# A change to a kernel

A Trainium2 kernel in Tile for eight cores. Each change is traced through the code before it is run; then its result is given, and at the end why.

## The inputs

From the reference program:

~~~python
D_MODEL = 1024
BATCH = 1
SEQ = 1024
DEPTH = 1
GRID_W = 64
CTX_LEN = 256
N_MOD = 6
MLSTM_HEADS = 4
MLSTM_DQK = 128
MLSTM_DV = 256
MLSTM_CHUNK = 64
CONV_K = 5
DIFF_HEADS = 8
DIFF_HEAD_DIM = 64
Q_BLOCK = 128
ROPE_BASE = 10000.0
ROPE_AXIS_DIM = DIFF_HEAD_DIM // 2
ROPE_FREQS = ROPE_AXIS_DIM // 2
FFN_HIDDEN = -(-8 * D_MODEL // (3 * 256)) * 256
M_QK_W = MLSTM_HEADS * MLSTM_DQK
M_V_W = MLSTM_HEADS * MLSTM_DV
M_GATES = 4 * MLSTM_HEADS
DA_W = DIFF_HEADS * 2 * DIFF_HEAD_DIM
IN_SIZES = (M_QK_W, M_QK_W, M_V_W, M_V_W, M_GATES, DA_W, DA_W, DA_W, D_MODEL, D_MODEL)
IN_WIDTH = sum(IN_SIZES)
IN_SPLIT_POINTS = tuple(int(s) for s in np.cumsum(IN_SIZES)[:-1])
kernel_name = 'hybrid_mlstm_diffattn_dit_block'
_drawn_inputs = setup_float32
def setup_float32(seed: int = 0) -> dict:
    key = jax.random.key(0)
    ks = jax.random.split(key, 32)
    def nrm(k, shape, s):
        return jax.random.normal(k, shape, jnp.float32) * s
    fg_base = jnp.linspace(3.0, 6.0, MLSTM_HEADS, dtype=jnp.float32)[None, :]
    b_gate = jnp.concatenate([
        nrm(ks[9], (DEPTH, MLSTM_HEADS), 0.1),
        fg_base + nrm(ks[10], (DEPTH, MLSTM_HEADS), 0.1),
        nrm(ks[11], (DEPTH, MLSTM_HEADS), 0.1),
        fg_base + nrm(ks[12], (DEPTH, MLSTM_HEADS), 0.1)], axis=-1)
    return {
        'x': nrm(ks[0], (BATCH, SEQ, D_MODEL), 1.0),
        'c': nrm(ks[1], (BATCH, D_MODEL), 1.0),
        'ctx': nrm(ks[2], (BATCH, CTX_LEN, D_MODEL), 1.0),
        'c_ctx': nrm(ks[3], (D_MODEL,), 1.0),
        'w_mod': nrm(ks[4], (DEPTH, D_MODEL, N_MOD * D_MODEL), D_MODEL ** -0.5),
        'b_mod': nrm(ks[5], (DEPTH, N_MOD * D_MODEL), 0.02),
        'norm1': 1.0 + nrm(ks[6], (DEPTH, D_MODEL), 0.02),
        'norm2': 1.0 + nrm(ks[7], (DEPTH, D_MODEL), 0.02),
        'w_in': nrm(ks[8], (DEPTH, D_MODEL, IN_WIDTH), D_MODEL ** -0.5),
        'b_gate': b_gate,
        'conv_w': nrm(ks[13], (DEPTH, CONV_K, 2 * M_QK_W), CONV_K ** -0.5),
        'conv_b': nrm(ks[14], (DEPTH, 2 * M_QK_W), 0.02),
        'mlstm_norm': 1.0 + nrm(ks[15], (DEPTH, M_V_W), 0.02),
        'q_norm': 1.0 + nrm(ks[16], (DEPTH, DIFF_HEAD_DIM), 0.02),
        'k_norm': 1.0 + nrm(ks[17], (DEPTH, DIFF_HEAD_DIM), 0.02),
        'lam_vecs': nrm(ks[18], (DEPTH, 4, DIFF_HEAD_DIM), 0.1),
        'diff_norm': 1.0 + nrm(ks[19], (DEPTH, 2 * DIFF_HEAD_DIM), 0.02),
        'w_branch_a': nrm(ks[20], (DEPTH, M_V_W, D_MODEL), M_V_W ** -0.5),
        'w_branch_b': nrm(ks[21], (DEPTH, DA_W, D_MODEL), DA_W ** -0.5),
        'w_out': nrm(ks[22], (DEPTH, D_MODEL, D_MODEL), D_MODEL ** -0.5),
        'w_ffn_in': nrm(ks[23], (DEPTH, D_MODEL, 2 * FFN_HIDDEN), D_MODEL ** -0.5),
        'w_ffn_out': nrm(ks[24], (DEPTH, FFN_HIDDEN, D_MODEL), FFN_HIDDEN ** -0.5),
    }
def setup_float32(seed=0):
    import zlib
    import numpy as np
    out = dict(_drawn_inputs(seed))
    spreads = {}
    factors = {'norm1': 8.0,
     'norm2': 11.518,
     'conv_b': 200.0,
     'mlstm_norm': 94.022,
     'q_norm': 8.0,
     'k_norm': 8.0,
     'diff_norm': 80.003}
    for name, (base, spread) in spreads.items():
        noise = np.random.default_rng([zlib.crc32(name.encode()), seed]).standard_normal(out[name].shape)
        drawn = base * np.exp(spread * noise) if base else spread * noise
        out[name] = jnp.asarray(drawn.astype(out[name].dtype))
    for name, factor in factors.items():
        out[name] = (out[name] * factor).astype(out[name].dtype)
    return out
def setup_inputs():
    return {k: jnp.asarray(v).astype(jnp.bfloat16) for k, v in setup_float32(0).items()}
~~~

## The kernel

This version passes the check below. Parts that the changes do not touch are left out, as marked.

~~~python
import contextlib
import math
import ml_dtypes
import numpy as np
import concourse.bass as bass
from concourse import mybir
BF = mybir.dt.bfloat16
F32 = mybir.dt.float32
F16 = mybir.dt.float16
AF = mybir.ActivationFunctionType
ALU = mybir.AluOpType
AX = mybir.AxisListType
GROUPS = [list(range(8))]
EPS = 1e-6
DBG = None
def input_shard_spec():
    r = ("core_a", "core_b", "hbm")
    return {"c": (None, r), "c_ctx": (r,), "w_mod": (None, r, None)}
def _bf(a):
    return np.ascontiguousarray(np.asarray(a, np.float32).astype(ml_dtypes.bfloat16))
def _consts():
    d = np.arange(128)
# ... lines 23 to 49 left out
def kernel(tc, ins, outs):
    nc = tc.nc
    V, S, T, P, Y = nc.vector, nc.scalar, nc.tensor, nc.gpsimd, nc.sync
    def dump(name, ap):
        if DBG is not None:
            t = nc.dram_tensor("dbg_" + name, list(ap.shape), ap.dtype)
            nc.sync.dma_start(out=t[:], in_=ap)
            DBG.append(name)
# ... lines 58 to 69 left out
    ):
        turn = [0]
        def ps(shape, dt=F32, tag="a", name=None):
            if tag == "a3":
                tag = "aac"[turn[0] % 3]
                turn[0] += 1
            return pp.tile(shape, dt, tag=tag, bufs={"a": 2, "b": 2, "c": 1, "acc": 3}[tag], name=name or tag)
        def w8(pool, n, shape, name):
            return pool.tile(shape, BF, tag="w", bufs=n, name=name)
        cb = cp.tile([128, 1536], BF, name="cb")
        cf = cp.tile([128, 512], F32, name="cf")
        selt = cp.tile([42, 10, 128], BF, name="selt")
# ... lines 82 to 87 left out
        ident16 = cp.tile([128, 128], F16, name="ident16")
        tri = [cf[:, 128:256], cf[:, 256:384]]
        onesf = cf[:, 384:512]
        epsb = cp.tile([128, 6], F32, name="epsb")
        modT = kp.tile([128, 16, 2], F32, name="modT")
        modT2 = kp.tile([128, 32], F32, name="modT2")
        g2bc = kp.tile([128, 1024], F32, name="g2bc")
        vec1 = kp.tile([128, 56], F32, name="vec1")
        vec2 = kp.tile([128, 18], F32, name="vec2")
        vecr1 = kp.tile([56, 128], BF, name="vecr1")
        vecr2 = kp.tile([18, 128], BF, name="vecr2")
        A = kp.tile([128, 16], F32, name="A")
        A2 = kp.tile([128, 8], F32, name="A2")
        lamt = kp.tile([128, 4], F32, name="lamt")
        hcb = kp.tile([128, 1], F32, name="hcb")
        mn8 = kp.tile([128, 1], F32, name="mn8")
        xoT = kp.tile([128, 8, 128], BF, name="xoT")
        gmsg = kp.tile([128, 8, 3, 128], F16, name="gmsg")
        gall = kp.tile([128, 8, 3, 128], F16, name="gall")
        hAmsg = kp.tile([128, 8, 128], BF, name="hAmsg")
        hBmsg = kp.tile([128, 8, 128], BF, name="hBmsg")
        hAall = kp.tile([128, 8, 128], BF, name="hAall")
        hBall = kp.tile([128, 8, 128], BF, name="hBall")
        def exchange(dst, src, name, ns=None, **pat):
            with tc.collective(replica_groups=GROUPS, shared_outs=[dst], sems=1, stream=name) as cc:
                (recv,) = cc.sems
                inc = cc.remote_dma_broadcast_einops(dst, src, remote_sem=recv, **pat)
                kw = {} if ns is None else {"expected_ns": ns}
                cc.wait_inc(recv, inc, acquire=[dst], **kw)
        def after(dma, *srcs):
            for src in srcs:
                tc.add_manual_dep(dma.ins, src.ins.name,
                                  mybir.DependencyInfo(mybir.DependencyClass.Sync, mybir.DependencyReason.DATA),
                                  reason="keep the queues free for the exchange")
            return dma
        def act_set(name):
            return tc.keep_in_program_order(nc.scalar.preload_act_table_set(name))
        A2A = dict(rearrange="R p S f -> S p R f")
        AG = dict(repeat="R p f -> S p R f")
# ... lines 127 to 130 left out
        ):
            qaug = [mp.tile([128, 1024], F16, name="q1aug"), mp.tile([128, 1024], F16, name="q2aug")]
            kaug = [mp.tile([128, 1280], F16, name="k1aug"), mp.tile([128, 1280], F16, name="k2aug")]
            VV = mp.tile([128, 10, 2, 130], BF, name="VV")
            g16 = mp.tile([128, 10, 16], F32, name="g16")
            qT = mp.tile([128, 1024], F16, name="qT")
            kT = mp.tile([128, 1280], F16, name="kT")
            ktok = mp.tile([128, 10, 128], F16, name="ktok")
            chunks = [(0, 512), (512, 512), (1024, 256)]
            with tc.sbuf_pool(name="pa", bufs=1) as pa:
                xnT = pa.tile([128, 8, 1280], F16, name="xnT")
                Wt = pa.tile([128, 6, 8, 128], BF, name="Wt")
                Wv = pa.tile([128, 8, 272], BF, name="Wv")
                wma = pa.tile([128, 2048], BF, tag="wma", bufs=1, name="wma")
                wmb = pa.tile([128, 4096], BF, name="wmb")
                xall = pa.tile([128, 10, 1024], BF, tag="big", bufs=1, name="xall")
                cs = mp.tile([128, 2048], F16, tag="cs", bufs=1, name="cs")
                ct = pa.tile([128, 2], BF, name="ct")
                sc = pa.tile([128, 2], F16, name="sc")
                lamr = mp.tile([128, 256], BF, name="lamr")
                bg = pa.tile([128, 16], BF, name="bg")
                diag = pa.tile([128, 5, 128], F16, name="diag")
# ... lines 153 to 162 left out
                def x_load(t):
                    return Y.dma_start(out=xall[:, t:t + 2, :], in_=xv[:, t:t + 2, :] if t < 8 else cv)
# ... lines 165 to 168 left out
                sg = pa.tile([128, 2], F32, name="sg")
# ... lines 170 to 173 left out
                def mod_part(wm, nj, ni, name):
                    mine = pa.tile([128, nj * ni], F32, name="mine_" + name)
                    gat = mp.tile([128, 8, nj * ni], F32, name="gat_" + name)
                    pm = ps([128, nj * ni], tag="b", name="pm")
                    for j in range(nj):
                        T.matmul(pm[:, j * ni:(j + 1) * ni], wm[:, j * 128:(j + 1) * 128], sc[:, 0:ni],
                                 start=True, stop=True)
                    cpy = V.tensor_copy(mine[:], pm[:])
                    exchange(gat[:], mine[:], "mod_" + name, None, **AG)
                    return gat, cpy
                gat, mine_a = mod_part(wma, 16, 2, "a")
                qkb = pa.tile([128, 2568], F16, tag="wma", bufs=1, name="qkb")
# ... lines 186 to 209 left out
                ssq = pa.tile([128, 10], F32, name="ssq")
                rst = pa.tile([128, 10], F32, name="rst")
# ... lines 212 to 215 left out
                for n_ in (4, 4, 2):
                    dt_ = pa.tile([128, 4, 128], F16, tag="sq", bufs=2, name="dx")
                    dx += [dt_[:, u, :] for u in range(n_)]
                def square(t, eng):
                    if eng is S:
                        junk = pa.tile([128, 1024], BF, tag="junk", bufs=1, name="junk")
                        S.activation(out=junk[:], in_=xt[t], func=AF.Square, accum_out=ssq[:, t:t + 1])
                    else:
                        junk = pa.tile([128, 1024], BF, tag="junk2", bufs=1, name="junk2")
                        eng.scalar_tensor_tensor(junk[:], xt[t], 1.0, xt[t], op0=ALU.mult, op1=ALU.mult, accum_out=ssq[:, t:t + 1])
                def rstd(t0):
                    S.activation(out=rst[:, t0:t0 + 2], in_=ssq[:, t0:t0 + 2], func=AF.Ln, scale=1.0 / 1024, bias=epsb[:, 5:6])
                    S.activation(out=rst[:, t0:t0 + 2], in_=rst[:, t0:t0 + 2], func=AF.Exp, scale=-0.5)
                def diagonal(t0):
                    for t in (t0, t0 + 1):
                        V.tensor_scalar_mul(dx[t], ident16[:], rst[:, t:t + 1])
                pxs = {}
                def px_mm(c0, cn):
                    for k in range(8):
                        px = ps([128, 512], tag=("a3", "acc")[k % 2], name="px")
                        for u in range(cn // 128):
                            t = c0 // 128 + u
                            T.matmul(px[:, u * 128:(u + 1) * 128], xt[t][:, k * 128:(k + 1) * 128], dx[t], start=True, stop=True)
                        pxs[k] = px
                        yield k
                def px_out(c0, cn, k, eng):
                    i = 0 if c0 < 1024 else 1
                    o_ = xnT[:, k, c0:c0 + cn]
                    if eng is S:
                        S.activation(out=o_, in_=pxs[k][:, 0:cn], func=AF.Identity,
                                     scale=A[:, i * 8 + k:i * 8 + k + 1], bias=mv[:, i, k:k + 1])
                    else:
                        V.tensor_scalar(o_, pxs[k][:, 0:cn], A[:, i * 8 + k:i * 8 + k + 1], mv[:, i, k:k + 1],
                                        op0=ALU.mult, op1=ALU.add)
                def transposed(c0, cn, extra):
                    for k in px_mm(c0, cn):
                        px_out(c0, cn, k, (V, S)[k % 2 if k < 6 or cn > 256 else 1])
                        for fn, *args in extra.get(k, ()):
                            fn(*args)
                def vd_tile(t, tag="a3"):
                    p_ = ps([128, 272], tag=tag, name="pvd")
                    for k in range(8):
                        T.matmul(p_[:], xnT[:, k, t * 128:(t + 1) * 128], Wv[:, k, :], start=(k == 0), stop=(k == 7))
                    S.copy(VV[:, t, :, 0:128], p_[:, 0:256].rearrange("p (a b) -> p a b", a=2))
                    S.copy(g16[:, t, :], p_[:, 256:272])
# ... lines 261 to 286 left out
                def w_slice(dst, base):
                    after(Y.dma_start(out=dst, in_=wv_[:, :, bass.ds(pid * 128 + base, 128)]), gate)
# ... lines 289 to 304 left out
                xo = pa.tile([128, 1024], BF, tag="junk2", bufs=1, name="xo")
                after(Y.dma_start(out=xo[:], in_=x_in[bass.ds(pid * 128, 128), :]), gate)
                def proj_fm(sl, c0, cn, name, tag="a3"):
                    p_ = ps([128, 512], tag=tag, name=name)
                    for k in range(8):
                        T.matmul(p_[:, 0:cn], Wt[:, sl, k, :], xnT[:, k, c0:c0 + cn], start=(k == 0), stop=(k == 7))
                    return p_
                roff = [2, 514, 1030]
                def pqk(n):
                    (c0, cn), ro = chunks[n], roff[n]
                    p_ = proj_fm(0, c0, cn, "pqk", "b")
                    S.copy(qkraw[:, ro:ro + cn], p_[:, 0:cn])
# ... lines 317 to 335 left out
                def dq_proj(isk, n):
                    c0, cn = chunks[n]
                    p_ = proj_fm(1 + isk, c0, cn, "pdq", "a3")
                    qg = pa.tile([128, 512], F16, tag="qg", bufs=2, name="qg")
                    if isk:
                        S.activation(out=qg[:, 0:cn], in_=p_[:, 0:cn], func=AF.Identity, scale=vec2[:, 16:17])
                    else:
                        V.tensor_scalar_mul(qg[:, 0:cn], p_[:, 0:cn], vec2[:, 15:16])
                    sq = pa.tile([128, 512], BF, tag="sq", bufs=2, name="sq")
                    S.activation(out=sq[:, 0:cn], in_=p_[:, 0:cn], func=AF.Square)
                    qks[isk, n] = qg, sq
                def dq_rope(isk, n):
# ... lines 348 to 351 left out
                    rq = pa.tile([128, 512], F32, tag="ftmp", bufs=4, name="rq")
# ... lines 353 to 356 left out
                    if c0 < 1024:
                        pr = ps([128, 512], tag="acc", name="pr")
                        T.matmul(pr[:, 0:cn], rot, qg[:, 0:cn], start=True, stop=True)
                        t1 = pa.tile([128, 512], F32, tag="ftmp", bufs=4, name="t1")
                        t2 = pa.tile([128, 512], F32, tag="ftmp", bufs=4, name="t2")
# ... lines 362 to 369 left out
                def xo_mm():
                    po = ps([128, 8, 128], BF, tag="b", name="po")
                    for k in range(8):
                        T.transpose(po[:, k, :], xo[:, k * 128:(k + 1) * 128], ident)
                    S.copy(xoT[:], po[:])
                def mod_rest():
                    box["gat2"] = mod_part(wmb, 32, 1, "b")[0]
                mx = mp.tile([128, 2, 8, 3], F32, name="mx")
                ya = mp.tile([128, 8, 128], F16, name="ya")
                mneg = mp.tile([128, 2, 8], F32, name="mneg")
                mnb = mp.tile([128, 2, 8], BF, name="mnb")
                NB1 = 36
                units = [(4 * g + t, j, hd) for g in range(2) for j in range(3) for t in range(4) for hd in range(2)]
                def max_units(us, tag):
                    for t, j, hd in us:
                        c0, cn = chunks[j]
                        p_ = ps([128, 512], tag=tag, name="pS")
                        T.matmul(p_[:, 0:cn], qaug[hd][:, t * 128:(t + 1) * 128], kaug[hd][:, c0:c0 + cn],
                                 start=True, stop=True)
                        V.tensor_reduce(mx[:, hd, t, j:j + 1], p_[:, 0:cn], axis=AX.X, op=ALU.max)
                def max_done(g):
                    V.tensor_reduce(mneg[:, :, 4 * g:4 * g + 4], mx[:, :, 4 * g:4 * g + 4, :], axis=AX.X, op=ALU.max)
                    V.tensor_scalar_mul(mnb[:, :, 4 * g:4 * g + 4], mneg[:, :, 4 * g:4 * g + 4], -1.0)
                def max_rows(g, tag):
                    for hd in range(2):
                        r = (64, 0)[hd]
                        p_ = ps([128, 512], tag=tag, name="pmx")
                        for u in range(4):
                            T.matmul(p_[r:r + 1, u * 128:(u + 1) * 128], mnb[:, hd, 4 * g + u:4 * g + u + 1], ident,
                                     start=True, stop=True)
                        S.mul(qaug[hd][r:r + 1, g * 512:(g + 1) * 512], p_[r:r + 1, :], 1.0 / 64)
                hh = pid // 2
                def ktok_mm(t):
                    if t % 5 == 0:
                        box["k"] = ps([128, 5, 128], F16, tag="b", name="pk")
                    T.transpose(box["k"][:, t % 5, :], kT[:, t * 128:(t + 1) * 128], ident16[:])
                    if t % 5 == 4:
                        S.copy(ktok[:, t - 4:t + 1, :], box["k"][:])
                def ga_mm(j, c0, k, evac=True):
                    if k == 0:
                        box["g"] = ps([128, 512], tag="a3", name="pga")
                    T.matmul(box["g"][:], Wt[:, 3 + j, k, :], xnT[:, k, c0:c0 + 512], start=(k == 0), stop=(k == 7))
                    if k == 7 and evac:
                        ga_out(j, c0)
                def ga_out(j, c0):
                    gdst = gmsg[:, c0 // 128:c0 // 128 + 4, j, :]
                    S.activation(out=gdst, in_=box["g"][:].rearrange("p (a b) -> p a b", a=4), func=AF.Tanh, scale=0.5)
                    if j == 0:
                        V.tensor_scalar(gdst, gdst, 1.0, mn8[:], op0=ALU.add, op1=ALU.mult)
                def ga_raw(j, c0, ks):
                    for k in ks:
                        ga_mm(j, c0, k, False)
                    if 7 in ks:
                        S.copy(gmsg[:, c0 // 128:c0 // 128 + 4, j, :], box["g"][:].rearrange("p (a b) -> p a b", a=4))
                IG = mp.tile([128, 2, 10], F32, name="IG")
                LF = mp.tile([128, 2, 10], F32, name="LF")
                fx = mp.tile([128, 2, 10], F32, name="fx")
                ab = mp.tile([128, 2, 10], F32, name="ab")
                bcs = mp.tile([128, 2, 10], F32, name="bcs")
                a_ = mp.tile([128, 2, 10], F32, name="a_")
                bL = mp.tile([1, 2, 10], F32, name="bL")
                aT = mp.tile([10, 2, 128], F32, name="aT")
                Gm = [mp.tile([10, 128], F32, name=f"G{d}") for d in range(2)]
                gL = mp.tile([1, 2, 10], F32, name="gL")
                mr = mp.tile([1, 2, 11], F32, name="mr")
                mrow = mp.tile([1, 4, 10], F32, name="mrow")
                bc = mp.tile([128, 4, 10], F32, name="bc")
                pcs = mp.tile([10, 2], F32, name="pcs")
                pcl = mp.tile([10, 2], F32, name="pcl")
                Mrow = [mp.tile([10, 128], F32, name=f"M{d}") for d in range(2)]
                Mhl = [mp.tile([42, 128], BF, name=f"Mhl{d}") for d in range(2)]
# ... lines 441 to 443 left out
                def gsel(g, t0, tn):
                    return gs[:, g, t0:t0 + tn, bass.ds(hh, 1)].rearrange("p t o -> p (t o)")
                def gates_0():
                    V.tensor_tensor(g16[:], g16[:], bg[:].unsqueeze(1).to_broadcast([128, 10, 16]), op=ALU.add)
                    for dst, g0 in ((IG, 0), (fx, 1)):
                        V.tensor_copy(dst[:, 0, 0:2], gsel(g0, 8, 2))
                        V.tensor_copy(dst[:, 0, 2:10], gsel(g0, 0, 8))
                        V.tensor_copy(dst[:, 1, :], gsel(g0 + 2, 0, 10))
                    with tc.issue_after(lnset.ins):
                        S.activation(out=ab[:], in_=fx[:], func=AF.Abs)
                        S.activation(out=ab[:], in_=ab[:], func=AF.Exp, scale=-1.0)
                        S.activation(out=ab[:], in_=ab[:], func=AF.Ln, bias=1.0)
                    V.scalar_tensor_tensor(LF[:], fx[:], 0.0, ab[:], op0=ALU.min, op1=ALU.subtract)
                def gates_1():
                    pb_ = ps([128, 2, 10], tag="b", name="pcs")
                    for d in range(2):
                        T.matmul(pb_[:, d, :], tri[d], LF[:, d, :], start=True, stop=True)
                    V.tensor_copy(bcs[:], pb_[:])
                    V.tensor_sub(a_[:], IG[:], bcs[:])
                    prow = ps([1, 2, 10], tag="b", name="prow")
                    T.matmul(prow[:], onesf[:, 0:1], LF[:], start=True, stop=True)
                    V.tensor_copy(bL[:], prow[:])
                def gates_2():
                    pt_ = ps([10, 2, 128], tag="b", name="paT")
                    for d in range(2):
                        T.transpose(pt_[:, d, :], a_[:, d, :], identf)
                    V.tensor_copy(aT[:], pt_[:])
                    V.tensor_tensor_scan(Gm[0][:], aT[:, 0, :], aT[:, 0, :], -1e30, op0=ALU.max, op1=ALU.max)
                    V.tensor_tensor_scan(Gm[1][:, ::-1], aT[:, 1, ::-1], aT[:, 1, ::-1], -1e30, op0=ALU.max, op1=ALU.max)
# ... lines 473 to 496 left out
                def gates_5():
                    pMt = ps([128, 2, 10], tag="a3", name="pMt")
                    for d in range(2):
                        T.transpose(pMt[:, d, :], Mrow[d][:], identf[0:10, 0:10])
                    V.tensor_copy(Mt[:], pMt[:])
                lsc = math.log(128.0 ** -0.5)
                Mt = mp.tile([128, 2, 10], F32, name="Mt")
                ir = [mp.tile([10, 128], F16, name=f"ir{d}") for d in range(2)]
                emn = mp.tile([128, 2, 10], F32, name="emn")
                wsx = mp.tile([128, 2, 10], F32, name="wsx")
                dec = mp.tile([128, 2, 10], F32, name="dec")
                abias = mp.tile([128, 2, 10], F32, name="abias")
                def gates_6():
                    V.tensor_scalar(pcl[:], pcs[:], lsc, None, op0=ALU.add)
                    for d in range(2):
                        S.activation(out=ir[d][:], in_=Mrow[d][:], func=AF.Exp, scale=-1.0, bias=pcl[:, d:d + 1])
                    V.tensor_add(emn[:], bcs[:], Mt[:])
                    S.activation(out=emn[:], in_=emn[:], func=AF.Exp, scale=-1.0)
                    V.tensor_sub(wsx[:], a_[:], bc[:, 2:4, :])
                    S.activation(out=wsx[:], in_=wsx[:], func=AF.Exp)
                    V.tensor_sub(dec[:], bc[:, 0:2, :], bc[:, 2:4, :])
                    S.activation(out=dec[:], in_=dec[:], func=AF.Exp)
                    V.tensor_scalar(abias[:], a_[:], lsc, None, op0=ALU.add)
                def conv(n):
                    (c0, cn), ro = chunks[n], roff[n]
                    p_ = ps([128, 512], tag="acc", name="pcv")
                    for tap in range(5):
                        T.matmul(p_[:, 0:cn], diag[:, tap, :], qkraw[:, ro + tap - 2:ro + tap - 2 + cn],
                                 start=(tap == 0), stop=(tap == 4))
                    th = pa.tile([128, 512], F32, tag="ftmp", bufs=4, name="th")
                    hu = pa.tile([128, 512], F32, tag="ftmp", bufs=4, name="hu")
                    S.activation(out=th[:, 0:cn], in_=p_[:, 0:cn], func=AF.Tanh, scale=0.5, bias=hcb[:])
                    V.tensor_scalar(hu[:, 0:cn], p_[:, 0:cn], 0.5, hcb[:], op0=ALU.mult, op1=ALU.add)
                    V.scalar_tensor_tensor(qkc[:, c0:c0 + cn], th[:, 0:cn], 1.0, hu[:, 0:cn], op0=ALU.add, op1=ALU.mult)
# ... lines 531 to 535 left out
                qkall = pa.tile([128, 8, 1280], F16, tag="big", bufs=1, name="qkall")
# ... lines 537 to 573 left out
                sdq = mp.tile([128, 4096], BF, tag="cs", bufs=1, name="sdq")
                SD = {(hf, d): sdq[:, (2 * hf + d) * 512:(2 * hf + d + 1) * 512] for hf in range(2) for d in range(2)}
# ... lines 576 to 578 left out
                wvt = mp.tile([128, 9, 2, 129], BF, name="wvt")
                def m_weigh(n_):
                    for d in range(2):
                        s_ = seq[d][n_]
                        P.tensor_scalar_mul(wvt[:, n_, d, :], VV[:, nat[d][s_], 0, 0:129], wsx[:, d, s_:s_ + 1])
                def m_scores(hf):
                    psS = ps([128, 512], tag="b", name="psS")
                    for u in range(4):
                        c = hf * 4 + u
                        T.matmul(psS[:, u * 128:(u + 1) * 128], kT[:, c * 128:(c + 1) * 128], qT[:, c * 128:(c + 1) * 128],
                                 start=True, stop=True)
                    sS = pa.tile([128, 512], F32, tag="ftmp", bufs=4, name="sS")
                    S.copy(sS[:], psS[:])
                    box["sS"] = sS
                def m_decay(hf, d):
                    pD = ps([128, 512], tag="b", name="pD")
                    T.matmul(pD[:], ident, mask4[d], start=True, stop=False)
                    for u in range(4):
                        s_ = nat[d].index(hf * 4 + u)
                        sub = pD[:, u * 128:(u + 1) * 128]
                        T.matmul(sub, selt[:, s_, :], Mhl[d][:], start=False, stop=(u == 3))
                    Dt = pa.tile([128, 512], BF, tag="sq", bufs=2, name="Dt")
                    for u in range(4):
                        s_ = nat[d].index(hf * 4 + u)
                        S.activation(out=Dt[:, u * 128:(u + 1) * 128], in_=pD[:, u * 128:(u + 1) * 128], func=AF.Exp,
                                     bias=abias[:, d, s_:s_ + 1])
                    (V, P)[d].tensor_mul(SD[hf, d], box["sS"][:], Dt[:])
                def m_inter(d, hf):
                    pQ = ps([128, 512], tag="b", name="pQ")
                    for u in range(4):
                        T.matmul(pQ[:, u * 128:(u + 1) * 128], selt[0:10, nat[d].index(hf * 4 + u), :], ir[d][:], start=True, stop=True)
                    V.tensor_mul(qi[d][:, hf * 512:(hf + 1) * 512], pQ[:], qT[:, hf * 512:(hf + 1) * 512])
                todo = []
                def ga_all(j, c0):
                    return [(0.22, ga_mm, (j, c0, k)) for k in range(8)]
                def copies():
                    S.copy(qT[:], qkall[:, bass.ds(hh, 1), 0:1024].rearrange("p o f -> p (o f)"))
                    S.copy(kT[:], qkall[:, bass.ds(hh + 4, 1), :].rearrange("p o f -> p (o f)"))
                todo.append((0.0, ga_out, (1, 0)))
                todo += ga_all(1, 512)[0:4]
                todo.append((0.2, gates_3, ()))
                todo += ga_all(1, 512)[4:8]
                todo.append((0.0, copies, ()))
                todo += ga_all(0, 0)[0:2]
                todo.append((0.2, gates_4, ()))
                todo += ga_all(0, 0)[2:8]
                todo.append((0.2, gates_5, ()))
                todo.append((0.0, gates_6, ()))
                todo += [(0.08, ktok_mm, (t,)) for t in range(10)]
                for t in range(9):
                    todo.append((0.0, m_weigh, (t,)))
                dwork = [(0.3, m_scores, (0,)), (0.8, m_decay, (0, 0)), (0.3, m_inter, (0, 0)), (0.8, m_decay, (0, 1)), (0.3, m_inter, (1, 0)), (0.5, mod_rest, ()),
                         (0.3, m_scores, (1,)), (0.8, m_decay, (1, 0)), (0.3, m_inter, (0, 1)), (0.8, m_decay, (1, 1)), (0.3, m_inter, (1, 1))]
                fill = ga_all(0, 512) + [(0.4, xo_mm, ())] + ga_all(2, 0) + ga_all(2, 512)
                while dwork or fill:
                    todo += dwork[0:1] + fill[0:4]
                    dwork, fill = dwork[1:], fill[4:]
                period = sum(c for c, _, _ in todo) / ((NB1 - 3) // 3)
                sofar, n_ = -0.5, 3
                for cost, fn, args in todo:
                    if fn is gates_3:
                        box["hold"] = True
                    if not box.get("hold") and n_ < NB1 and sofar >= (n_ // 3 - 1) * period:
                        max_units(units[n_:n_ + 3], "acc")
                        n_ += 3
                        if n_ == 27:
                            max_done(0)
                    if n_ >= NB1 - 3 and "rows" not in box:
                        box["rows"] = True
                        max_rows(0, "a3")
                    if fn is ga_mm and args == (2, 512, 7):
                        ga_mm(2, 512, 7)
                        act_set("natural_log_exp_and_others")
                        continue
                    fn(*args)
                    if fn is gates_4:
                        box["hold"] = False
                    sofar += cost
                assert n_ == NB1 and box["rows"]
                late.close()
                region.close()
                gat2 = box["gat2"]
                exchange(gall[:].rearrange("p r j f -> p r (j f)"), gmsg[:].rearrange("p r j f -> p r (j f)"), "gates", 5000, **A2A)
            dump("q1", qaug[0][0:64, :])
            dump("k2", kaug[1][64:128, :])
            dump("VV", VV[:])
            dump("g16", g16[:])
            dump("qT", qT[:])
            dump("gall", gall[:])
            dump("modT2", modT2[:])
            w2 = stack.enter_context(tc.sbuf_pool(name="w2", bufs=1, reuse_waits="tile"))
            wfi = ins["w_ffn_in"][0].rearrange("(k p) c -> p k c", p=128)
            wfo = ins["w_ffn_out"][0].rearrange("(k p) c -> p k c", p=128)
            N1, N2 = 5, 7
            w_ = w8(w2, N2, [128, 4, 1024], "w_out1")
            Y.dma_start(out=w_[:], in_=ins["w_out"][0].rearrange("(k p) c -> p k c", p=128)[:, 4:8, :])
            wab.append(w_)
            wi, wo = [], []
            def load_wi(pool, n, gate=None):
                gI = len(wi)
                wt = w8(pool, n, [128, 2, 8, 256], f"wi{gI}")
                for s_ in range(2):
                    dma = Y.dma_start(out=wt[:, s_], in_=wfi[:, :, s_ * 2816 + gI * 256:s_ * 2816 + gI * 256 + 256])
                    if gate is not None:
                        after(dma, gate)
                wi.append(wt)
            def load_wo(pool, n):
                q = len(wo)
                j, i = q // 3, q % 3
                nk = (8, 8, 6)[i]
                wt = w8(pool, n, [128, 8, 512], f"wo{q}")
                Y.dma_start(out=wt[:, 0:nk], in_=wfo[:, 8 * i:8 * i + nk, j * 512:(j + 1) * 512])
                wo.append(wt)
            for _ in range(4):
                load_wi(w2, N2)
            with tc.sbuf_pool(name="pb", bufs=1, reuse_waits="tile") as pb:
                early = [pb.tile([128, 512], BF, tag="PT", bufs=6, name="PT") for _ in range(6)]
                NUM = pb.tile([128, 8, 2, 129], F32, tag="NUM", bufs=1, name="NUM")
                hb_ = pb.tile([128, 8, 128], BF, tag="hb_", bufs=1, name="hb_")
                def m_state(n_):
                    pk_ = ps([128, 2, 129], tag="b", name="pkv")
                    for d in range(2):
                        T.matmul(pk_[:, d, :], ktok[:, nat[d][seq[d][n_]], :], wvt[:, n_, d, :], start=True, stop=True)
                    Cn = pb.tile([128, 2, 129], F32, tag="C", bufs=2, name="Cn")
                    if n_ == 0:
                        V.tensor_copy(Cn[:], pk_[:])
                    else:
                        for d in range(2):
                            s_ = seq[d][n_]
                            V.scalar_tensor_tensor(Cn[:, d, :], box["C"][:, d, :], dec[:, d, s_:s_ + 1], pk_[:, d, :],
                                                   op0=ALU.mult, op1=ALU.add)
                    box["C"] = Cn
                    Cb = pb.tile([128, 2, 129], BF, tag="Cb", bufs=3, name="Cb")
                    V.tensor_copy(Cb[:], Cn[:])
                    box["Cb", n_] = Cb
                def m_out(n_):
                    m = n_ - 2
                    po_ = ps([128, 2, 129], tag="b", name="pnum")
                    for d in range(2):
                        t = nat[d][seq[d][n_]]
                        T.matmul(po_[:, d, :], SD[t // 4, d][:, (t % 4) * 128:(t % 4 + 1) * 128], VV[:, t, 0, 0:129], start=True, stop=False)
                        T.matmul(po_[:, d, :], qi[d][:, t * 128:(t + 1) * 128], box["Cb", n_ - 1][:, d, :], start=False, stop=True)
                    S.copy(NUM[:, m], po_[:])
                def m_fin(m0):
                    if True:
                        rr = pb.tile([128, 4, 2], F32, tag="rr", bufs=2, name="rr")
                        den = NUM[:, m0:m0 + 4, :, 128]
                        V.scalar_tensor_tensor(rr[:], den, -1.0, den, op0=ALU.mult, op1=ALU.max)
                        V.tensor_max(rr[:, :, 0], rr[:, :, 0], emn[:, 0, 2 + m0:6 + m0])
                        V.tensor_max(rr[:, :, 1], rr[:, :, 1], emn[:, 1, 4 - m0:8 - m0][:, ::-1])
                        V.reciprocal(rr[:], rr[:])
                        for d in range(2):
                            (V, P)[d].tensor_mul(NUM[:, m0:m0 + 4, d, 0:128], NUM[:, m0:m0 + 4, d, 0:128],
                                                 rr[:, :, d].unsqueeze(2).to_broadcast([128, 4, 128]))
                        if m0 == 4:
                            V.tensor_add(hb_[:], NUM[:, :, 0, 0:128], NUM[:, ::-1, 1, 0:128])
                def m_send():
                    ph = ps([128, 8, 128], BF, tag="a", name="ph")
                    for t in range(8):
                        T.transpose(ph[:, t, :], hb_[:, t, :], ident)
                    V.tensor_copy(hAmsg[:], ph[:])
                    exchange(hAall[:], hAmsg[:], "hA", None, **A2A)
                aunits = [(0, kt, hd) for kt in range(10) for hd in range(2)] + [(1, kt, hd) for hd in range(2) for kt in range(10)]
                PTs, accs = {}, {}
                place = [[(0, 0), (0, 1), (0, 2), (1, 0), (1, 1), (1, 2), (2, 0), (2, 1)],
                         [(0, 0), (0, 1), (0, 2), (2, 0), (1, 0), (1, 1), (1, 2), (3, 0)]]
                def a_score(i):
                    g, kt, hd = aunits[i]
                    p_ = ps([128, 512], name="pE")
                    T.matmul(p_[:], kaug[hd][:, kt * 128:(kt + 1) * 128], qaug[hd][:, g * 512:(g + 1) * 512], start=True, stop=True)
                    PT = early.pop(0) if early else pb.tile([128, 512], BF, tag="PT", bufs=6, name="PT")
                    S.activation(out=PT[:], in_=p_[:], func=AF.Exp)
                    PTs[i] = PT
                def a_value(i):
                    g, kt, hd = aunits[i]
                    if g not in accs:
                        accs[g] = [ps([128, 3, 129], tag="bbc"[q] if g else "acc", name=f"acc{q}") for q in range(3)]
                    if g and hd and len(accs[g]) == 3:
                        box["pot", 0] = ps([128, 4, 128], BF, tag="acc", name="pot")
                        accs[g].append(ps([128, 3, 129], tag="acc", name="acc3"))
                    acc = accs[g]
                    for u in range(4):
                        q = hd * 4 + u
                        b_, s_ = place[g][q]
                        T.matmul(acc[b_][:, s_, :], PTs[i][:, u * 128:(u + 1) * 128], VV[:, kt, 1, 0:129],
                                 start=(kt == 0 and s_ == 0), stop=(kt == 9), skip_group_check=True)
                def den(g, q0, q1, rl):
                    q = q0
                    while q < q1:
                        b_, s_ = place[g][q]
                        n_ = sum(1 for p in place[g][q:q1] if p[0] == b_)
                        V.reciprocal(rl[:, q:q + n_], accs[g][b_][:, s_:s_ + n_, 128])
                        q += n_
                def att_first(g):
                    rl = pb.tile([128, 9], F32, tag="rl", bufs=2, name="rl")
                    o_ = pb.tile([128, 4, 128], F32, tag="o_", bufs=1, name="o_")
                    den(g, 0, 4, rl)
                    for u in range(4):
                        b_, s_ = place[g][u]
                        V.tensor_scalar_mul(o_[:, u, :], accs[g][b_][:, s_, 0:128], rl[:, u:u + 1])
                    box["o", g] = o_, rl
                def att_second(g):
                    o_, rl = box["o", g]
                    den(g, 4, 8, rl)
                    V.tensor_scalar_mul(rl[:, 4:8], rl[:, 4:8], lamt[:, 2:3])
                    osq = pb.tile([128, 4, 128], F32, tag="osq", bufs=1, name="osq")
                    oss = pb.tile([128, 4], F32, tag="oss", bufs=2, name="oss")
                    for u in range(4):
                        i = 4 + u
                        b_, s_ = place[g][i]
                        V.scalar_tensor_tensor(o_[:, u, :], accs[g][b_][:, s_, 0:128], rl[:, i:i + 1], o_[:, u, :],
                                               op0=ALU.mult, op1=ALU.add)
                    for u in range(4):
                        if g and u < 3:
                            S.activation(out=osq[:, u, :], in_=o_[:, u, :], func=AF.Square, accum_out=oss[:, u:u + 1])
                        else:
                            V.scalar_tensor_tensor(osq[:, u, :], o_[:, u, :], 1.0, o_[:, u, :], op0=ALU.mult, op1=ALU.mult,
                                                   accum_out=oss[:, u:u + 1])
                    box["oss", g] = oss
                def att_norm(g):
                    o_, oss = box["o", g][0], box["oss", g]
                    S.activation(out=oss[:], in_=oss[:], func=AF.Ln, scale=1.0 / 128, bias=epsb[:, 5:6])
                    S.activation(out=oss[:], in_=oss[:], func=AF.Exp, scale=-0.5)
                    ob = pb.tile([128, 4, 128], BF, tag="ob", bufs=1, name="ob")
                    if g:
                        V.tensor_mul(ob[:, 0:2], o_[:, 0:2], oss[:, 0:2].unsqueeze(2).to_broadcast([128, 2, 128]))
                        for u in (2, 3):
                            S.activation(out=ob[:, u, :], in_=o_[:, u, :], func=AF.Copy, scale=oss[:, u:u + 1])
                    else:
                        V.tensor_mul(ob[:], o_[:], oss[:].unsqueeze(2).to_broadcast([128, 4, 128]))
                    box["ob", g] = ob
                def att_send(g):
                    ob = box["ob", g]
                    pt_ = box["pot", 0] if g == 0 else ps([128, 4, 128], BF, tag="acc", name="pot")
                    for u in range(4):
                        T.transpose(pt_[:, u, :], ob[:, u, :], ident)
                    V.tensor_scalar(hBmsg[:, 4 * g:4 * g + 4, :], pt_[:], vec2[:, 17:18], 1.0 - (0.8 - 0.6 * math.exp(0.0)),
                                    op0=ALU.mult, op1=ALU.mult)
                rounds = [(m_state, (0,)), (m_state, (1,)), (m_state, (2,))]
                for n_ in range(2, 10):
                    rounds.append((m_out, (n_,)))
                    if n_ < 8:
                        rounds.append((m_state, (n_ + 1,)))
                rest = [(max_units, (units[n_:n_ + 2], "b")) for n_ in range(NB1, 48, 2)]
                def mod_done():
                    V.tensor_reduce(modT2[:], gat2[:].rearrange("p r f -> p f r"), axis=AX.X, op=ALU.add)
                    V.tensor_add(modT2[:], modT2[:], vec1[:, 24:56])
                    V.tensor_scalar_mul(modT2[:, 0:8], modT2[:, 0:8], 0.5)
                    V.tensor_scalar(A2[:], modT2[:, 16:24], 1.0, 32.0, op0=ALU.add, op1=ALU.mult)
                    V.tensor_mul(A2[:], A2[:], vec2[:, 0:8])
                hsq = pb.tile([128, 8, 128], BF, name="hsq")
                rsA = pb.tile([128, 4, 128], F32, name="rsA")
                hg = pb.tile([128, 8, 128], F32, tag="NUM", bufs=1, name="hg")
                hAn = pb.tile([128, 8, 128], BF, tag="hb_", bufs=1, name="hAn")
                def ha_square():
                    gate = V.tensor_mul(hsq[:], hAall[:], hAall[:])
                    load_wi(w2, N2, gate)
                    load_wi(w2, N2, gate)
                def ha_sum():
                    pss_ = ps([128, 4, 128], tag="acc", name="pss")
                    for h in range(4):
                        for j in range(2):
                            T.matmul(pss_[:, h, :], onesb, hsq[:, 2 * h + j, :], start=(j == 0), stop=(j == 1))
                    S.activation(out=rsA[:], in_=pss_[:], func=AF.Ln, bias=epsb[:, 1:2])
                    S.activation(out=rsA[:], in_=rsA[:], func=AF.Exp, scale=-0.5)
                def ha_gate():
                    V.tensor_mul(hg[:], hAall[:], gall[:, :, 0, :])
                def ha_scale():
                    for j in range(2):
                        V.tensor_mul(hAn[:].rearrange("p (h j) f -> p h j f", j=2)[:, :, j, :],
                                     hg[:].rearrange("p (h j) f -> p h j f", j=2)[:, :, j, :], rsA[:])
                def fm_half(w_, rhs, name, hf, tag="a", p_=None, us=range(4)):
                    p_ = ps([128, 4, 128], tag=tag, name=name) if p_ is None else p_
                    for u in us:
                        c = hf * 4 + u
                        for k in range(8):
                            T.matmul(p_[:, u, :], w_[k // 4][:, k % 4, c * 128:(c + 1) * 128], rhs[:, k, :],
                                     start=(k == 0), stop=(k == 7))
                    return p_
                def ya_half(hf, u0=0, u1=4):
                    box["ya", hf] = fm_half(wab[0:2], hAn, "pya", hf, "acc", box.get(("ya", hf)), range(u0, u1))
                def ya_out(hf):
                    V.scalar_tensor_tensor(ya[:, 4 * hf:4 * hf + 4, :], gall[:, 4 * hf:4 * hf + 4, 1, :], 1.0, box["ya", hf][:], op0=ALU.add, op1=ALU.mult)
                lp = pb.tile([128, 2, 64], F32, name="lp")
                lv = lamr[:].rearrange("p (a b) -> p a b", b=64)
                def lam_sums():
                    for j in range(2):
                        V.tensor_mul(lp[:, j, :], lv[:, 2 * j, :], lv[:, 2 * j + 1, :])
                    V.tensor_reduce(lamt[:, 0:2], lp[:], axis=AX.X, op=ALU.add)
                def lam_done():
                    S.activation(out=lamt[:, 0:2], in_=lamt[:, 0:2], func=AF.Exp)
                    V.tensor_sub(lamt[:, 2:3], lamt[:, 1:2], lamt[:, 0:1])
                    V.tensor_scalar(lamt[:, 2:3], lamt[:, 2:3], -(0.8 - 0.6 * math.exp(0.0)), None, op0=ALU.add)
                def step_at(table, i):
                    for fn, *args in table.get(i, ()):
                        fn(*args)
                table = {}
                def at(i, fn, *args):
                    table.setdefault(i, []).append((fn, *args))
                for q, u_ in enumerate(units[NB1:]):
                    at(q, max_units, [u_], "c")
                last = len(units) - NB1 - 1
                at(last + 1, max_done, 1)
                at(last + 2, max_rows, 1, "b")
                for q, (fn, args) in enumerate(rounds):
                    at(1 + q, fn, *args)
                    if args == (5,) and fn is m_out:
                        at(4 + q, m_fin, 0)
                at(19, m_fin, 4)
                at(25, m_send)
                at(26, att_second, 0)
                at(33, att_norm, 0)
                at(36, att_send, 0)
                at(36, att_first, 1)
                at(17, lam_sums)
                at(18, lam_done)
                at(28, mod_done)
                at(31, ha_square)
                at(33, ha_sum)
                at(31, ha_gate)
                at(38, ha_scale)
                with tc.manual_schedule(engines={mybir.EngineType.PE, mybir.EngineType.DVE, mybir.EngineType.Activation}):
                    nxt = 0
                    for i in range(40):
                        while nxt < min(40, i + (3 if i < 14 else 4 if i < 16 else 5 if i < 17 else 6)):
                            a_score(nxt)
                            nxt += 1
                        if i != 20:
                            step_at(table, i)
                        a_value(i)
                        if i == 20:
                            step_at(table, i)
                        if i == 19:
                            att_first(0)
                    att_second(1)
                    ya_half(0)
                    att_norm(1)
                    ya_half(1, 0, 2)
                    att_send(1)
                    ya_half(1, 2, 4)
                    ya_out(0)
                    ya_out(1)
                exchange(hBall[:], hBmsg[:], "hB", None, **A2A)
            with tc.sbuf_pool(name="tail", bufs=1, reuse_waits="tile") as tp:
                yT = tp.tile([128, 8, 128], BF, name="yT")
                yb = tp.tile([128, 8, 128], F32, tag="f4", bufs=2, name="yb")
                mark = V.tensor_copy(lamt[:, 3:4], hBall[:, 0, 0:1])
                load_wi(w1, N1, mark)
                load_wi(w1, N1, mark)
                for hf in range(2):
                    p_ = fm_half(wab[2:4], hBall, "pyb", hf)
                    V.scalar_tensor_tensor(yb[:, 4 * hf:4 * hf + 4, :], gall[:, 4 * hf:4 * hf + 4, 2, :], 1.0, p_[:], op0=ALU.add, op1=ALU.mult)
                    V.tensor_add(yT[:, 4 * hf:4 * hf + 4, :], ya[:, 4 * hf:4 * hf + 4, :], yb[:, 4 * hf:4 * hf + 4, :])
                load_wi(w1, N1)
                load_wi(w1, N1)
                x2T = tp.tile([128, 8, 128], F32, name="x2T")
                pz = [ps([128, 2, 128], tag=t_, name="pz") for t_ in "aacb"]
                where = [(c // 2, c % 2) for c in range(8)]
                for kh in range(2):
                    for c, (b_, u) in enumerate(where):
                        for k in range(4 * kh, 4 * kh + 4):
                            T.matmul(pz[b_][:, u, :], wab[4 + kh][:, k % 4, c * 128:(c + 1) * 128], yT[:, k, :],
                                     start=(k == 0 and u == 0), stop=(k == 7), skip_group_check=True)
                for c, (b_, u) in enumerate(where):
                    V.scalar_tensor_tensor(x2T[:, c, :], pz[b_][:, u, :], modT2[:, c:c + 1], xoT[:, c, :], op0=ALU.mult, op1=ALU.add)
                load_wi(w1, N1)
                load_wo(w2, N2)
                dump("x2T", x2T[:])
                x2q = tp.tile([128, 8, 128], BF, tag="sq2", bufs=1, name="x2q")
                for c0, cn in ((0, 4), (4, 2), (6, 2)):
                    S.activation(out=x2q[:, c0:c0 + cn, :], in_=x2T[:, c0:c0 + cn, :], func=AF.Square)
                pr2 = ps([128, 128], tag="b", name="pr2")
                for k in range(8):
                    pr2_mm = T.matmul(pr2[:], onesb, x2q[:, k, :], start=(k == 0), stop=(k == 7))
                def gate_rows():
                    for j in range(2):
                        pg = ps([128, 4, 128], tag="acc", name="pg")
                        for u in range(4):
                            c = 24 + 4 * j + u
                            T.matmul(pg[:, u, :], modT2[:, c:c + 1].to_broadcast([128, 128]), identf, start=True, stop=True)
                        box["pg", j] = pg
                def gate_rows_out():
                    for j in range(2):
                        P_ = box["pg", j][:].rearrange("p a b -> p (a b)")
                        with tc.issue_after(xn_last.ins):
                            V.tensor_copy(g2bc[:, j * 512:(j + 1) * 512], P_)
                with tc.issue_after(pr2_mm.ins):
                    gate_rows()
                rs2 = tp.tile([128, 128], F32, name="rs2")
                S.activation(out=rs2[:], in_=pr2[:], func=AF.Ln, bias=epsb[:, 2:3])
                S.activation(out=rs2[:], in_=rs2[:], func=AF.Exp, scale=-0.5)
                xnn = tp.tile([128, 8, 128], F32, tag="f4", bufs=2, name="xnn")
                xn2 = tp.tile([128, 8, 128], BF, name="xn2")
                for c0, cn in ((0, 2), (2, 3), (5, 3)):
                    V.tensor_mul(xnn[:, c0:c0 + cn, :], x2T[:, c0:c0 + cn, :], rs2[:].unsqueeze(1).to_broadcast([128, cn, 128]))
                for k in range(8):
                    if k < 4:
                        S.activation(out=xn2[:, k, :], in_=xnn[:, k, :], func=AF.Identity, scale=A2[:, k:k + 1], bias=modT2[:, 8 + k:9 + k])
                    else:
                        xn_last = V.tensor_scalar(xn2[:, k, :], xnn[:, k, :], A2[:, k:k + 1], modT2[:, 8 + k:9 + k], op0=ALU.mult, op1=ALU.add)
                gate_rows_out()
                hT = tp.tile([128, 22, 128], BF, name="hT")
                for gI in range(11):
                    pf = ps([128, 2, 2, 128], tag="acc", name="pf")
                    for s_ in range(2):
                        for u in range(2):
                            for k in range(8):
                                T.matmul(pf[:, s_, u, :], wi[gI][:, s_, k, u * 128:(u + 1) * 128], xn2[:, k, :],
                                         start=(k == 0), stop=(k == 7))
                    sa = tp.tile([128, 2, 128], F32, tag="sa", bufs=2, name="sa")
                    S.activation(out=sa[:], in_=pf[:, 0], func=AF.Silu)
                    V.tensor_mul(hT[:, 2 * gI:2 * gI + 2, :], pf[:, 1], sa[:])
                    if gI < 5:
                        load_wo(w2, N2)
                x2k = tp.tile([128, 8, 128], F32, tag="f4", bufs=2, name="x2k")
                for hf in range(2):
                    p_ = ps([128, 4, 128], tag="b", name="px2")
                    for u in range(4):
                        T.transpose(p_[:, u, :], x2T[:, hf * 4 + u, :], identf)
                    with tc.issue_after(xn_last.ins):
                        V.tensor_copy(x2k[:, hf * 4:hf * 4 + 4, :], p_[:])
                held = []
                ov = outs[0][0].rearrange("(r p) f -> p r f", p=128)
                for q, (c0, cn) in enumerate(((0, 256), (256, 256), (512, 256), (768, 256))):
                    j, o0 = c0 // 512, c0 % 512
                    sl = slice(c0, c0 + cn)
                    pout = ps([128, 512], tag="a", name="pout")
                    for k in range(22):
                        T.matmul(pout[:, 0:cn], hT[:, k, :], wo[3 * j + k // 8][:, k % 8, o0:o0 + cn], start=(k == 0), stop=(k == 21))
                    ot = tp.tile([128, 512], F32, tag="ot", bufs=1, name="ot")
                    ob_ = tp.tile([128, cn], BF, name=f"ob_{q}")
                    V.tensor_mul(ot[:, 0:cn], pout[:, 0:cn], g2bc[:, sl])
                    ob_op = V.tensor_add(ob_[:], ot[:, 0:cn], x2k[:].rearrange("p a b -> p (a b)")[:, sl])
                    oall = w8(w1, N1, [128, 8, cn], f"oall{q}")
                    exchange(oall[:], ob_[:], f"out{q}", None, **AG)
                    if held:
                        after(*held.pop(), ob_op)
                    held.append(((Y, S)[q % 2].dma_start(out=ov[:, :, sl], in_=oall[:]),))
~~~

## The check

Each version is built for the chip and then run in the instruction-level simulator with its race detector on. The run must end, and the outputs must be finite and agree with the reference within bounds. A version can fail by a data race, a semaphore race, a deadlock, NaN or inf, wrong values, a read of memory that it has not written, or a refusal by the build. The simulator fills memory that was never written with NaN and refuses most reads of bytes that still belong to an earlier tile. Tile gives a tile its slot at its first write; tiles of one tag take their slots in the order in which the code first writes them, while other ready work may be reordered; a deadlock over slots is found when the kernel is built.

## Change 1, to the kernel above

~~~diff
--- before.py
+++ after.py
@@ -771,7 +771,7 @@
                         q += n_
                 def att_first(g):
                     rl = pb.tile([128, 9], F32, tag="rl", bufs=2, name="rl")
-                    o_ = pb.tile([128, 4, 128], F32, tag="o_", bufs=1, name="o_")
+                    o_ = pb.tile([128, 4, 128], F32, tag="o_", bufs=2, name="o_")
                     den(g, 0, 4, rl)
                     for u in range(4):
                         b_, s_ = place[g][u]
@@ -842,7 +842,7 @@
                     S.activation(out=rsA[:], in_=pss_[:], func=AF.Ln, bias=epsb[:, 1:2])
                     S.activation(out=rsA[:], in_=rsA[:], func=AF.Exp, scale=-0.5)
                 def ha_gate():
-                    V.tensor_mul(hg[:], hAall[:], gall[:, :, 0, :])
+                    P.tensor_mul(hg[:], hAall[:], gall[:, :, 0, :])
                 def ha_scale():
                     for j in range(2):
                         V.tensor_mul(hAn[:].rearrange("p (h j) f -> p h j f", j=2)[:, :, j, :],
@@ -889,10 +889,10 @@
                 at(26, att_second, 0)
                 at(33, att_norm, 0)
                 at(36, att_send, 0)
-                at(36, att_first, 1)
+                at(32, att_first, 1)
                 at(17, lam_sums)
                 at(18, lam_done)
-                at(28, mod_done)
+                at(18, mod_done)
                 at(31, ha_square)
                 at(33, ha_sum)
                 at(31, ha_gate)
~~~

### Trace

1. The diff, hunk by hunk.
 - `o_`: tag "o_" in pool pb, bufs 1 to 2; one slot is 4*128*4 = 2048 bytes per partition.
 - `ha_gate`: the multiply of `hAall` (BF) and `gall[:, :, 0, :]` (F16) into `hg` (F32, tag "NUM", bufs 1) moves from V to P.
 - `att_first(1)` moves from step 36 to step 32; it touches `accs[1]`, `rl`, `o_`.
 - `mod_done` moves from step 28 to step 18; it touches `gat2`, `vec1`, `modT2`, `A2`, `vec2`.

2. When is group 1, head 0 complete? `aunits` puts group 0 at indices 0..19, then `(1, kt, hd) for hd in range(2) for kt in range(10)`: head 0 at 20..29, head 1 at 30..39. `att_first(1)` reads q 0..3, which only head 0 writes (`q = hd * 4 + u`). Step 32 runs `step_at` before `a_value(32)`, so `a_value(29)`, with kt == 9 and stop, is already issued. The values are final.

3. Do later matmuls share banks with those reads? place[1] for q 0..3 is (0,0), (0,1), (0,2), (2,0); q 4..7 is (1,0), (1,1), (1,2), (3,0). Head 0 uses banks 0 and 2, head 1 uses banks 1 and 3. From step 30 the PE writes only banks 1 and 3, so the reads at 32 meet no PE write in their bank. The `start` flags at kt == 0 for head 1 clear banks 1 and 3 only. `acc3` is allocated at i = 30, when hd becomes 1 and the list has 3 entries, so it exists before step 32. `den(1, 0, 4, rl)` groups q 0..2 (n_=3) and q 3 (n_=1), both within banks 0 and 2.

4. Which `o_` and `rl` tiles are alive? `o_` of group 0 is written at step 19 and read by `att_second(0)` at 26 and `att_norm(0)` at 33. Group 1's `o_` is first written at 32, before that last read. With one slot under a fixed engine order DVE would wait on its own later instruction; `bufs=2` gives the second slot, so it closes. `rl` already has bufs=2 and two tiles in all. `box["o", g]` is keyed by g, so names do not mix. `osq` and `oss` stay first written at 26 and after the loop; their order is unchanged.

5. Does 2048 extra bytes fit in pb? Pool sizes elsewhere are partly left out (lines 58 to 69, 127 to 130), so the total cannot be formed; growth is 2 KiB. pb opens after the `pa` and `mp` regions, and `mp` still holds large tiles. This stays a small residual risk.

6. Are the operands of `P.tensor_mul` legal? All three are SBUF tiles: `hAall`, `gall`, `hg`; PSUM is absent. Mixed dtypes with fp32 output: P already runs `tensor_mul` with F32 and BF inputs in `m_decay`, and the Trainium skill's GPSIMD page describes the ordinary elementwise path as computing in fp32. F16 as an input is one more stream dtype on the same path.

7. Who orders `hg`? `hg` takes the NUM slot. The last NUM readers are V's `V.tensor_add(hb_[:], NUM...)` at step 19 (with P's multiply for d=1 before it). The P write waits for the release of NUM, whose users all precede step 31. `ha_scale` at 38 on V reads `hg`; Tile generates that semaphore. P is not in `manual_schedule`'s engine set, so could its instruction sit behind something needing V's step 38? P's earlier work includes `m_weigh`, `m_decay` and `m_fin`, none depending on later steps. hB depends on `att_send(1)`, written after; the P multiply depends on hA's arrival only. No cycle appears. DVE and P contention over the shared port only delays.

8. Are `mod_done`'s inputs ready at 18? `gat2` is filled by the exchange in `mod_rest`, queued before the loop; `acquire=[dst]` orders the read. `vec1`, `vec2` come from omitted early lines, read elsewhere earlier (`vec2[:, 16:17]` in `dq_proj`). Could the DVE wait hang? The exchange "mod_b" needs `mine_b`, copied by V in the todo list before this block on every core, so its sends do not depend on step 18. `modT2` consumers are all in the tail. The order in step 18 is lam_sums at 17, then lam_done, mod_done; lamt columns are disjoint from `modT2`.

9. Does an earlier wait delay `m_fin(4)` at 19 into a cycle across cores? "hA" follows step 25 on each core; "mod_b" precedes all of it. The gates exchange also precedes. No core's mod message waits on hA, so no loop closes.

10. Does the early `att_first(1)` block a tag? It holds no new PSUM tile; the "acc" tiles are taken by `a_value(30)`, the `pss` of `ha_sum` at 33 by the slot of group 0's accumulators, which `att_second(0)` at 26 released. With acc having 3 slots: `pot` and `acc3` take two, `pss` the third; order unchanged. At 36 `att_send(0)` uses `pot`; unaffected.

11. Weighing: the riskiest access is group 1's `o_` write at 32 before `att_norm(0)` at 33, closed by `bufs=2`. The residue is space in pb and the P operand dtypes. The forecast is a pass.

Verdict before the run: it passes the check (chance of passing: 88 in 100).

### Result

The version passed the check.

## Why change 1 passed

A near version deadlocked:

~~~text
concourse.bass_interp.DeadlockException: Deadlock detected!
Tile o__1781 (needed by I-1784, InstTensorScalarPtr from kernel.py::778) is waiting for a slot of tag 'o_' (without tag= or offset=, a tile's tag is its name) of pool 'pb' (bufs=1); all of that tag's slots are held by o__1632.
Tile wo0_2118 (needed by I-2119, InstDMACopy from kernel.py::690) is waiting for a slot of tag 'w' of pool 'w2' (bufs=7); all of that tag's slots are held by w_out1_1227, wi0_1229, wi1_1232, wi2_1235, wi3_1238, wi4_1765, wi5_1768.
If the tiles on a line above must be live at the same time, raise bufs= for their tag or give some of them another tag.
[cut]
~~~

From that version to this one:

~~~diff
--- before.py
+++ after.py
@@ -772,5 +772,5 @@
                 def att_first(g):
                     rl = pb.tile([128, 9], F32, tag="rl", bufs=2, name="rl")
-                    o_ = pb.tile([128, 4, 128], F32, tag="o_", bufs=1, name="o_")
+                    o_ = pb.tile([128, 4, 128], F32, tag="o_", bufs=2, name="o_")
                     den(g, 0, 4, rl)
                     for u in range(4):
~~~

The change could most easily have broken at group 1's first write of `o_`. `at(32, att_first, 1)` puts `V.tensor_scalar_mul(o_[:, u, :], ...)` ahead of `at(33, att_norm, 0)`. There `V.tensor_mul(ob[:], o_[:], ...)` is the last read of group 0's `o_`.

DVE is in the engine set of `manual_schedule`, so it keeps this order. Two `o_` tiles are therefore live at once, and `bufs=2` gives each its own slot of 2048 bytes per partition.

The near version had `bufs=1`, and the shown diff between the two versions is that one line. Its message says `o__1781`, needed by I-1784 (`InstTensorScalarPtr`), waits while `o__1632` holds the only slot. The release of `o__1632` needs the multiply of step 33, which stands behind I-1784 on the same engine. The line for `wo0_2118` is likely a consequence: its seven holders are weight tiles whose readers come later.

In the kernel before the change, `at(36, att_first, 1)` came after step 33, so one slot was enough.

The deciding rule comes from the message and the stated Tile behaviour: a tile takes its slot at first write, and the old holder must be released first. The simulator pass settles nothing about the chip; there the version is not run.

The trace in hindsight. The forecast was right. Step 4 decided it: it sets the write at 32 against the read at 33, and says that with one slot DVE would wait on its own later instruction, which the near run shows.

Step 7 is false in "the P multiply depends on hA's arrival only": it also reads `gall`, filled by the "gates" exchange, and waits for the `NUM` slot.

Step 10 is false in "`pot` and `acc3` take two, `pss` the third". A slot is taken at first write, so the order is `acc3` at 30, `pss` at 33, `pot` at 36; three slots still suffice.

Step 5 left the space total open because of left-out lines, and step 11 left the operand dtypes on P open, which step 6 had argued by likeness to `m_decay`. The pass settles both for the build and the simulator.

To carry over. When a step in a fixed engine order is moved earlier, check whether its first write of a tagged tile now precedes the last read of the tag's previous tile on that engine, and count `bufs` against the tiles live at that point.
